# A change to a kernel

A Trainium2 kernel in raw Bass. Each change is traced through the code before it is run; then its result is given, and at the end why.

## The inputs

From the reference program:

~~~python
D_MODEL = 1024
BATCH = 1
SEQ = 256
DEPTH = 1
GRID_W = 64
N_META = 16
EPS = 1e-6
NA_HEADS = 8
NA_HEAD_DIM = 64
NA_WIDTH = NA_HEADS * NA_HEAD_DIM
NA_WIN_H = 8
NA_WIN_W = 16
HG_HEADS = 4
HG_DK = 128
HG_DV = 128
HG_KDIM = HG_HEADS * HG_DK
HG_VDIM = HG_HEADS * HG_DV
HG_CHUNK = 16
D_FF = 4 * D_MODEL
IN_SPLIT = (NA_WIDTH, NA_WIDTH, NA_WIDTH,
            HG_KDIM, HG_KDIM, HG_KDIM, HG_VDIM, HG_VDIM,
            D_MODEL, D_MODEL)
IN_COLS = sum(IN_SPLIT)
DEPTH_2 = 2
CHUNK = 64
POOL_WINDOWS = (2, 4, 8, 16)
POOL_GROUP = D_MODEL // 4
POOL_WIDTH = 4 * POOL_GROUP
SGU_LEN = 128
SGU_HEAD_DIM = 128
SGU_WIDTH = D_MODEL
SGU_HEADS = SGU_WIDTH // SGU_HEAD_DIM
GLA_HEADS = 4
GLA_KW = D_MODEL // 2
GLA_VW = D_MODEL
GLA_DK = GLA_KW // GLA_HEADS
GLA_DV = GLA_VW // GLA_HEADS
GLA_RANK = 16
GLA_TAU = 16.0
SB_HEAD_DIM = 128
SB_WIDTH = D_MODEL
SB_HEADS = SB_WIDTH // SB_HEAD_DIM
SB_QBLOCK = 128
EVEN_IN = sum(EVEN_SIZES)
ODD_IN = sum(ODD_SIZES)
N_ODD = DEPTH_2 // 2
def setup_inputs(seed=0):
    out = dict(first_inputs(seed))
    for name, value in second_inputs(seed + 1).items():
        if name != "x":
            out[name + "_2"] = value
    return out
def setup_inputs(seed=0):
    import zlib
    import numpy as np
    out = dict(_drawn_inputs(seed))
    spreads = {}
    factors = {'hg_norm': 3.026,
     'na_rpb': 6.484,
     'hg_lb_logits': 3.232,
     'pool_scale_2': 4.539,
     'sgu_norm_g_2': 8.0,
     'sgu_b_2': 3.517,
     'gla_gate_b_2': 7.006,
     'gla_norm_g_2': 8.0}
    for name, (base, spread) in spreads.items():
        noise = np.random.default_rng([zlib.crc32(name.encode()), seed]).standard_normal(out[name].shape)
        drawn = base * np.exp(spread * noise) if base else spread * noise
        out[name] = __import__('jax').numpy.asarray(drawn.astype(out[name].dtype))
    for name, factor in factors.items():
        out[name] = (out[name] * factor).astype(out[name].dtype)
    return out
~~~

## The kernel

This version passes the check below. Parts that the changes do not touch are left out, as marked.

~~~python
from contextlib import ExitStack
import numpy as np
import concourse.bass as bass
from concourse import mybir
F32 = mybir.dt.float32
F32R = mybir.dt.float32r
U8 = mybir.dt.uint8
ALU = mybir.AluOpType
ACT = mybir.ActivationFunctionType
AX = mybir.AxisListType
EPS = 1e-6
NRAW = 6
# ... lines 13 to 28 left out
def in_order(cols, parts, two):
    todo = [(i, q) for i in range(cols) for q in range(parts)]
    return sorted(todo, key=lambda iq: (iq[0] // 2, iq[1], iq[0]) if iq[0] < 2 else (iq[0], 0, 0)) if two else todo
BY_TURNS = ("o", "up0", "a", "qk")
def plan():
    out = []
    def mat(name, c0, c1, k0=0, nk=8, w=256, two=False):
        n = 1024 // w
        for i, q in in_order((c1 - c0) // w, nk // n, two):
# ... lines 38 to 46 left out
    mat("w_na_out", 0, 1024, nk=4)
    mat("w_in", 5632, 6144)
    mat("w_hg_out", 0, 1024, nk=4)
# ... lines 50 to 102 left out
SHARE = {n: k for k, names in SHARED.items() for n in names}
class Counts:
    def __init__(self, sem):
        self.sem, self.sems, self.n, self.last, self.value, self.by = sem, {}, {}, {}, {}, {}
# ... lines 107 to 114 left out
    def up(self, name, *events):
        key = SHARE.get(name, name)
        assert self.by.setdefault(key, self.owner) == self.owner, name
        self.n[key] = self.last[name] = self.n.get(key, 0) + 1
        for ev in events:
            assert not self.known or self.value[name, ev] == self.n[key], (name, ev)
            self.value[name, ev] = self.n[key]
        return self.of(name), 1
    def at(self, name, event):
        return self.of(name), self.value[name, event] if self.known else self.value.get((name, event), 1)
    def now(self, name):
        return self.of(name), self.last[name]
    def second(self):
        self.n, self.last, self.known = {}, {}, True
# ... lines 129 to 137 left out
    def wait_ge(self, sem, value):
        if self.reached.get(sem.name, 0) < value:
            self.reached[sem.name] = value
            self.real.wait_ge(sem, value)
# ... lines 142 to 161 left out
    def scalar_tensor_tensor(self, *a, **k):
        return self.real.scalar_tensor_tensor(*a, **k)
# ... lines 164 to 173 left out
class Walk:
# ... lines 175 to 190 left out
    def tiles(self, label, name, c0, c1, start, unit, leave, k0=0, nk=8, width=256, t0=0):
        nb, kn = width // 128, 8 if width == 128 else 4
        for n, q in in_order((c1 - c0) // width, nk // kn, label in BY_TURNS):
# ... lines 194 to 196 left out
            j = self.unit_of[name, k0 + kn * q, c0 + width * n]
            self.feed(j)
            unit(j, kn * q, kn, tiles)
            self.between()
            self.step()
            if kn * (q + 1) == nk:
                leave(tiles)
                self.left |= {(label, t) for t in tiles}
    def rows(self, label, name, c0, c1, start, unit, leave):
        width = min(512, c1 - c0)
        kn = 1024 // width
        for col in range(c0, c1, width):
            start(col - c0)
            for q in range(0, 8, kn):
                j = self.unit_of[name, q, col]
                self.feed(j)
                unit(j, q, kn, width, col - c0)
                self.between()
                if q + kn < 8:
# ... lines 216 to 241 left out
def build(nc, ws, par, cst, msk, xt, xk, biasd, negwd, late, bsd, wtd, crd, out):
# ... lines 243 to 246 left out
    with ExitStack() as ctx:
# ... lines 248 to 252 left out
        up, at, now = c.up, c.at, c.now
# ... lines 254 to 342 left out
        XA = (XAh[:, :, 16:272], XAl[:, :, 16:272])
# ... lines 344 to 396 left out
        def bk(*key):
            return banks[bank_of[key]] if c.known or key in bank_of else banks[0]
        AT_ONCE = ("mlp", "even", "fin", "odd")
        ALONE = ("k", "oo2", "zf", "a", "qk", "glr")
        def tile(label, t, n=256):
            if label in ALONE:
                return bk(label, t)[:, 0:n]
            return bk(label.rstrip("0123") if label[:4] == "down" else label, t // 2)[
                :, 256 * (t % 2):256 * (t % 2) + 256]
# ... lines 406 to 437 left out
        def last_unit(name, k0, c):
            return "unit", unit_of[name, k0, c]
# ... lines 440 to 446 left out
        def halves(a, b):
# ... lines 448 to 467 left out
        def sync_program(e):
            c.start("sp")
            e.dma_start(P[:, :], par).then_inc(one["par"], 16)
            for n in range(3):
                e.dma_start(hK[:, 2 * n:2 * n + 2, :], xk[:, 2 * n:2 * n + 2, :]).then_inc(x_sem[n], 16)
# ... lines 473 to 475 left out
            for i in range(1, len(items)):
                if i == 2:
                    e.dma_start(hK[:, 6:8, :], xk[:, 6:8, :]).then_inc(x_sem[3], 16)
# ... lines 479 to 498 left out
        def tensor_program(e):
# ... lines 500 to 505 left out
            class Banks:
                def __init__(self, base):
                    self.base, self.freed, self.i = base, [()] * 4, 0
                def take(self, *key):
                    while self.freed[self.i % 4] is None:
                        self.i += 1
                    n = self.i % 4
                    self.i += 1
                    for event in self.freed[n]:
                        e.wait_ge(*at(*event))
                    self.freed[n] = None
                    bank_of[key] = self.base + n
                    return banks[self.base + n]
                def give(self, key, *events):
                    self.freed[bank_of[key] - self.base] = events
            main, side = Banks(0), Banks(4)
            def three(dst, a, b, first, last, low_first):
                for n, (i, j) in enumerate([(1, 0), (0, 0), (0, 1)] if low_first else [(0, 1), (0, 0), (1, 0)]):
                    m = e.matmul(dst, a[i], b[j], start=first and n == 0, stop=last and n == 2)
                return m
            def three_wide(dst, a, b, first, last):
                width = dst.shape[1]
                for n, (i, j) in enumerate([(0, 1), (0, 0), (1, 0)]):
                    for c in range(0, width, 256):
                        m = e.matmul(dst[:, c:c + 256], a[i], b[j][:, c:c + 256], start=first and n == 0 and c == 0,
                                     stop=last and n == 2 and c + 256 == width)
                return m
            def two_wide(dst, a, b, first, last):
                width = dst.shape[1]
                for n in range(2):
                    for c in range(0, width, 256):
                        m = e.matmul(dst[:, c:c + 256], a, b[n][:, c:c + 256], start=first and n == 0 and c == 0,
                                     stop=last and n == 1 and c + 256 == width)
                return m
            def t_tiles(label, name, c0, c1, X, ready, freed, k0=0, nk=8, n0=0, n1=256, width=256, xk=0, t0=0,
                        ring_of=lambda t: main):
                if label not in ALONE:
                    t_pairs(label, name, c0, c1, X, ready, freed, main, k0, t0, None, nk, n0, xk)
                    return
                def start(tiles):
                    for t in tiles:
                        ring_of(t).take(label, t)
                def unit(j, q, kn, tiles):
                    if j == 0:
                        e.wait_ge(*at("first_low", 0))
                    else:
                        e.wait_ge(*low_at(j))
                    hi, lo = (x.rearrange("p (k n) -> p k n", n=width) for x in half(j))
# ... lines 554 to 560 stand in the diff
                            e.wait_ge(*at(*event))
                        s = slice(128 * b, 128 * b + 128)
                        last = q + k == nk - 1
                        m = three(bk(label, t)[:, 0:n1 - n0], (hi[:, k, s], lo[:, k, s]),
                                  (X[0][:, xk + q + k, n0:n1], X[1][:, xk + q + k, n0:n1]),
                                  q + k == 0, last, True)
# ... lines 567 to 572 stand in the diff
                w.tiles(label, name, c0, c1, start, unit, leave, k0, nk, width, t0)
            def first(label, name, X, site):
                t_tiles(label, name, 0, 1024, X, unnormed(site), lambda t: [(label + "_scaled", t)], n1=258,
                        ring_of=lambda t: side if t in (4, 5) else main)
            def t_pairs(label, name, c0, c1, X, ready, freed, ring, k0=0, t0=0, group=None, nk=8, n0=0, xk=0):
                base = label if group is None else label[:-1]
                opens, ends = group in (None, 0), group in (None, 3)
                of, cols = (in_halves, both_halves) if X is XU else (lambda x: x, lambda x: x[:, n0:n0 + 256])
                def start(tiles):
                    if opens:
                        ring.take(base, tiles[0] // 2)
                def unit(j, q, kn, tiles):
                    e.wait_ge(*low_at(j))
                    hi, lo = (x.rearrange("p (k n) -> p k n", n=256) for x in half(j))
                    for k in range(4):
                        for event in ready(xk + q + k):
                            e.wait_ge(*at(*event))
                        for b, t in enumerate(tiles):
                            s = slice(128 * b, 128 * b + 128)
                            m = three(of(tile(label, t)), (hi[:, k, s], lo[:, k, s]),
                                      (cols(X[0][:, xk + q + k, :]), cols(X[1][:, xk + q + k, :])),
                                      opens and q + k == 0 and b == 0, ends and q + k == nk - 1 and b == 1, True)
                    m.then_inc(*up("mm", *[("unit", j)] + [(label, t) for t in tiles] * (q + 4 == nk)))
                def leave(tiles):
                    if ends:
                        ring.give((base, tiles[0] // 2), *[event for t in tiles for event in freed(t)])
                w.tiles(label, name, c0, c1, start, unit, leave, k0, nk, t0=t0)
            def t_rows(label, name, c0, c1, X, ready, freed, tokens):
                def start(col):
                    for b in range(len(tokens)):
                        main.take(label, col, b)
                def unit(j, q, kn, width, col):
                    e.wait_ge(*low_at(j))
                    hi, lo = (x.rearrange("p (k n) -> p k n", n=width) for x in half(j))
                    for b, (t0, t1) in enumerate(tokens):
                        for k in range(kn):
                            for event in ready(q + k):
                                e.wait_ge(*at(*event))
                            last = q + k == 7
                            if t0 == META2:
                                e.wait_ge(*at("meta2", 0))
                                m = two_wide(bk(label, col, b)[0:t1 - t0, 0:width], XAh[:, q + k, t0:t1],
                                             (lo[:, k, :], hi[:, k, :]), q + k == 0, last)
                            else:
                                m = three_wide(bk(label, col, b)[0:t1 - t0, 0:width],
                                               (X[0][:, q + k, t0:t1], X[1][:, q + k, t0:t1]),
                                               (hi[:, k, :], lo[:, k, :]), q + k == 0, last)
                            ends = [(label, col, b)] * last + [("unit", j)] * (k == kn - 1 and b == len(tokens) - 1)
                            if ends:
                                m.then_inc(*up("mm", *ends))
# ... lines 623 to 625 left out
                w.rows(label, name, c0, c1, start, unit, leave)
            def square_sum(site, k, *freed):
                if k == 5 or site in AT_ONCE:
                    side.take("sums", site)
# ... lines 630 to 636 left out
            def square_sums(site, last, *freed, todo=((5,), (6, 7))):
                todo = list(todo)
                def go():
                    if todo and last in w.left:
                        for k in todo.pop(0):
# ... lines 642 to 650 left out
            X, XM = XA, (XAh, XAl)
            units = []
            def mean_squares():
                units.append(0)
                if len(units) == 3:
                    sums.clear()
                    e.wait_ge(*at("cleared", 3))
                    ps = side.take("sums", "mix")
# ... lines 659 to 668 left out
            def attention():
                for s in range(10):
                    if s < 8:
                        if s % 2 == 0:
                            pair = [side.take("scores", s + i) for i in range(2)]
# ... lines 674 to 684 left out
                    if 1 <= s <= 8:
                        S, ps = sP[(s - 1) % 3], side.take("turn", s - 1)
# ... lines 687 to 694 left out
                    if 2 <= s <= 9:
                        if s % 2:
                            p = s // 2 - 1
                            ps = side.take("pv", p)
# ... lines 699 to 701 left out
                            for b in range(2):
                                z, n = slice(0, 80) if b else slice(64, 112), slice(128 * b, 128 * b + 128)
# ... lines 704 to 716 left out
            ps = side.take("rcol")
# ... lines 718 to 726 left out
            t_tiles("zb", "w_in", 2560, 3072, X, X_of("mix"), lambda t: [("tanh", ("zb", t))])
            t_tiles("qh", "w_in", 1536, 2048, X, X_of("mix"), lambda t: [("silu", ("qh", t))])
            w.drain()
            def recurrence():
                yield
                def levels(g):
                    for b in LEVELS:
                        yield
                        ps = side.take("level", g, b)
# ... lines 736 to 764 left out
                for hh in range(4):
                    ps = side.take("ro", hh)
# ... lines 767 to 776 left out
                    if hh % 2 == 0:
                        side.take("rsum", hh // 2)
# ... lines 779 to 793 left out
            t_tiles("g20", "w_in", 3584, 5632, X, X_of("mix"), g20_free)
            w.steps = 2
            t_tiles("na", "w_na_out", 0, 1024, (B0h, B0l),
                    lambda k: [("na_high", k), ("na_low", k)], lambda t: [("na_mix", t)], nk=4)
            t_tiles("g20", "w_in", 5632, 6144, X, X_of("mix"), g20_free, t0=16)
            w.drain()
            t_tiles("hg", "w_hg_out", 0, 1024, (B0h, B0l),
                    lambda k: [("hg_high", k - 4), ("hg_low", k - 4)], lambda t: [("hg_mix", t)], nk=4, xk=4)
            square_sums("mlp", ("up0", 1), ("rs", "mlp"), todo=((), (7,)))
# ... lines 803 to 815 left out
            square_sums("even", ("down3", 7), ("rs", "even"), todo=((), (7,)))
# ... lines 817 to 825 left out
            t_rows("vn", "even_in", 2048, 3072, X, X_of("even"), lambda b, col: [("vn", (col, b))], HALVES)
            def pool_product(n):
                j = unit_of["pool_w", 4 * n, 0]
                e.wait_ge(*low_at(j))
                hi, lo = (x.rearrange("p (k n) -> p k n", n=256) for x in half(j))
                for t in range(4 * n, 4 * n + 4):
                    if t % 2 == 0:
                        main.take("pw", t // 2)
                    s, g = slice(128 * (t % 2), 128 * (t % 2) + 128), t // 2
                    for k in range(2):
# ... lines 836 to 838 left out
                        m = three(tile("pw", t), (hi[:, kk, s], lo[:, kk, s]),
                                  (B1h[:, 2 * g + k, 0:256], B1l[:, 2 * g + k, 0:256]), k == 0 and t % 2 == 0,
                                  k == 1 and t % 2 == 1, True)
                    if t % 2:
                        m.then_inc(*up("mm", ("pw", t - 1), ("pw", t), *[("unit", j)] * (t % 4 == 3)))
                        main.give(("pw", t // 2), ("ya0", t - 1), ("ya0", t))
            def sgu():
                for hh in range(8):
                    ps = side.take("sgu", hh)
# ... lines 848 to 856 left out
            t_tiles("ga", "even_in", 3072, 4096, X, X_of("even"), lambda t: [("silu", ("ga", t))])
            sums.clear()
            t_tiles("u", "even_in", 1024, 1536, X, X_of("even"), lambda t: [("zu", t)])
            pool_product(0)
            t_tiles("u", "even_in", 1536, 2048, X, X_of("even"), lambda t: [("zu", t)], t0=4)
            pool_product(1)
            w.drain()
            square_sums("fin", ("u", 7), ("rs", "fin"), todo=((), (7,)))
            t_tiles("gb", "even_in", 4096, 5120, X, X_of("even"), lambda t: [("silu", ("gb", t))])
# ... lines 866 to 868 left out
            square_sums("odd", ("eo1", 7), ("rs", "odd"), todo=((), (7,)))
            t_tiles("eo1", "even_out", 0, 1024, (B1h, B1l), lambda k: [("yb0_high", k), ("yb0_low", k)],
                    lambda t: [("h_eo", (1, t))], k0=8)
            def odd_first():
                for step in range(1, 12):
                    if step == 6:
                        ps = [side.take("lr", g) for g in range(2)]
                        e.wait_ge(*at("glr", 0))
                        e.wait_ge(one["late"], 16)
                        for j in range(2):
                            for g in range(2):
                                rows = slice(32 * g, 32 * g + 32)
# ... lines 881 to 887 left out
            def go_sum(hh):
                if hh % 2 == 0:
                    side.take("gsum", hh // 2)
# ... lines 891 to 893 left out
            def gla():
                for _ in range(5):
                    yield
                for hh in range(4):
                    ps = side.take("gs", hh)
# ... lines 899 to 914 left out
                    ps = side.take("go", hh)
                    e.wait_ge(*at("gla_at", hh))
                    e.wait_ge(*at("gv", (512 * (hh // 2), 1)))
                    for v in range(2):
                        vs = slice(256 * hh + 128 * v, 256 * hh + 128 * v + 128)
# ... lines 920 to 938 left out
            def low_rank(j, q, kn, tiles):
                e.wait_ge(*at("beside", 0))
                w2 = half(j)[0].rearrange("p (k n) -> p k n", n=128)
                for k in range(8):
                    for event in unnormed("odd")(k):
                        e.wait_ge(*at(*event))
# ... lines 945 to 947 left out
                m.then_inc(*up("mm", ("glr", 0), ("unit", j)))
            def low_rank_done(tiles):
                side.give(("glr", 0), ("glr_norm", 0))
            w.tiles("glr", "odd_in", 2048, 2176, lambda tiles: side.take("glr", 0), low_rank, low_rank_done, width=128)
            first("qk", "odd_in", F0, "odd")
            sums.clear()
            t_rows("gv", "odd_in", 1024, 2048, X, X_of("odd"), lambda b, col: [("gv", (col, b))], HALVES)
            w.steps = 2
            t_tiles("gcd", "odd_in", 5136, 7184, X, X_of("odd"), lambda t: [("silu", ("gcd", t))])
            w.drain()
            w.steps = 1
            def breaking(hh):
                j, p = hh % 2, hh // 2
                qq, kk, vv = kqv[p % 3]
                ps = side.take("sz", hh)
# ... lines 963 to 965 left out
                e.matmul(ps[:, 256:384], kk[:, j, 128:256], qq[:, j, 128:256], start=True,
                         stop=True).then_inc(*up("sz", hh))
                side.give(("sz", hh), ("sb_z", hh))
                yield
                ps = side.take("after", hh)
                e.wait_ge(*at("sb_high", hh))
                e.wait_ge(*at("sb_low", hh))
                e.wait_ge(*at("neg", 0))
                hi, lo = slp[hh % 2]
                for n, part in enumerate((lo, hi)):
                    e.matmul(ps[:, 0:384], neg[:, 128:256], part[:, :], start=n == 0, stop=False)
                    m = e.matmul(ps[:, 128:256], neg[:, 0:128], part[:, 256:384], start=False,
                                 stop=n == 1)
                m.then_inc(*up("after", hh))
                side.give(("after", hh), ("sb_sum", hh))
                yield
                ps = side.take("sov", hh)
                e.wait_ge(*at("sb_w", hh))
                e.wait_ge(*at("sb_v", (p, 1)))
                e.matmul(ps[:, 0:256], vv[:, 0, 128 * j:128 * j + 128], zs[hh % 3][:, 0:256], start=True, stop=False)
                e.matmul(ps[:, 128:256], vv[:, 1, 128 * j:128 * j + 128], zs[hh % 3][:, 256:384], start=False,
                         stop=True).then_inc(*up("sov", hh))
                side.give(("sov", hh), ("yb1", hh))
                yield
            for p in range(4):
                t_tiles(f"sq{p}", "odd_in", 2064 + 256 * p, 2320 + 256 * p, X, X_of("odd"),
                        lambda t: [("sb_q", 2 * p + t)])
                t_tiles(f"sk{p}", "odd_in", 3088 + 256 * p, 3344 + 256 * p, X, X_of("odd"),
                        lambda t: [("sb_k", 2 * p + t)])
                t_rows(f"sv{p}", "odd_in", 4112 + 256 * p, 4368 + 256 * p, X, X_of("odd"),
                       lambda b, col: [("sb_v", (p, b))], HALVES)
                w.side.append(in_turn(breaking(2 * p), breaking(2 * p + 1)))
# ... lines 998 to 1005 stand in the diff
                        e.wait_ge(*at("sq_add", ("out", 5)))
                    else:
                        e.wait_ge(*at("sq", ("out", 6) if k == 6 else ("out", 7, b)))
                    e.matmul(bk("sums", ("out", b))[:, n], cst_("ones"), sq_of("out", 0 if k == 5 else k)[:, n],
                             start=k == 5, stop=k == 7).then_inc(*up("sums", ("out", k, b)))
            def first_six():
                if ("oo1", 5) in w.left:
                    sums.clear()
                    last_sum(5)
            sums.append(first_six)
# ... lines 1016 to 1023 stand in the diff
            tables = []
            def table(name):
                if tables[-1:] != [name]:
                    e.preload_act_table_set(name)
                    tables.append(name)
            def feed_for(j):
                for i, u, it in feed.until(j + 1 + LEAD):
                    if it[0] == "m":
                        e.wait_ge(*landed(i))
                        if u >= NSPLIT:
                            e.wait_ge(*at("mm", ("unit", u - NSPLIT)))
                        if u == 0:
                            e.copy(half(u)[0][:, 512:1024], slot(i)[:, 512:1024]).then_inc(*up("high", u))
                        else:
                            e.copy(half(u)[0], slot(i)).then_inc(*up("high", u))
            w = Walk(unit_of, feed_for, nothing)
            class Ring:
                def __init__(self, n):
                    self.freed, self.i = [()] * n, 0
                def take(self):
                    while self.freed[self.i % len(self.freed)] is None:
                        self.i += 1
                    n = self.i % len(self.freed)
                    self.i += 1
                    for event in self.freed[n]:
                        e.wait_ge(*at(*event))
                    self.freed[n] = None
                    return n
                def give(self, n, *events):
                    self.freed[n] = events
            squares, thr = Ring(4), Ring(2)
            def tiles(label, name, c0, c1, leave, **k):
                w.tiles(label, name, c0, c1, nothing, nothing, leave, **k)
            def tanh_of(label, t, ps, event):
                n = thr.take()
                e.wait_ge(*at("mm", (label, t)))
                e.activation(th[n][:, 0:ps.shape[1]], ps, ACT.Tanh, scale=0.5).then_inc(*up("tanh", event))
                th_at[event] = n
# ... lines 1062 to 1068 left out
            def to(label, dst, name, event, scale=None, n=256):
                def leave(ts):
                    for t in ts:
                        e.wait_ge(*at("mm", (label, t)))
                        if scale is None:
                            e.copy(dst(t), tile(label, t, n)).then_inc(*up(name, event(t)))
                        else:
                            e.mul(dst(t), tile(label, t, n), scale(t)).then_inc(*up(name, event(t)))
                return leave
            def square(site, k, event, scale=1.0):
                n = squares.take()
                e.wait_ge(*at(*event))
# ... lines 1081 to 1095 left out
            def unnormed_high(site, dst, k, event, scale):
                e.wait_ge(*at(*event))
# ... lines 1098 to 1102 left out
            def shifted_high(site, layer, k):
                e.wait_ge(*at("xn", (site, k)))
                e.wait_ge(*at("mm", xa_end[site]))
# ... lines 1106 to 1174 left out
            def v_out(col):
                for b in range(3):
                    e.wait_ge(*at("mm", ("v", 0, b)))
# ... lines 1178 to 1180 left out
            def meta_rows(label, N, M):
                def leave(col):
                    for b in range(3):
                        d, n = (M[:, :], 32) if b == 0 else (N[:, b - 1, :], 128)
                        e.wait_ge(*at("mm", (label, col, b)))
# ... lines 1186 to 1209 left out
            def recurrence():
                yield
                def levels(g):
# ... lines 1213 to 1216 left out
                    last = None
                    for b in LEVELS:
                        if 0 < b < 256:
                            fh, bh, kfh, kbh, xh, yh = (halves(z, b) for z in (
# ... lines 1221 to 1224 left out
                            else:
                                e.wait_ge(*at("f_up", (g, last)))
                                e.wait_ge(*at("k_up", (g, last)))
                            e.wait_ge(*at("level", (g, last)))
# ... lines 1229 to 1232 left out
                        last = b
# ... lines 1234 to 1244 left out
                for hh in range(4):
                    n = squares.take()
# ... lines 1247 to 1268 left out
            def g20(ts):
                for t in ts:
# ... lines 1271 to 1274 left out
                    e.wait_ge(*at("mm", ("g20", t)))
# ... lines 1276 to 1278 left out
            tiles("na", "w_na_out", 0, 1024, nothing, nk=4)
            tiles("g20", "w_in", 5632, 6144, g20, t0=16)
            w.drain()
            def mixed(ts):
                for t in ts:
                    e.wait_ge(*at("mixed", t))
                    e.wait_ge(*at("mm", xa_end["x2"]))
                    e.copy(XAh[:, t, 16:272], gna[:, t, :]).then_inc(*up("x2_high", t))
            tiles("hg", "w_hg_out", 0, 1024, mixed, nk=4)
# ... lines 1288 to 1295 left out
            def up_to(label, g):
                def leave(ts):
                    for t in ts:
                        n = thr.take()
                        e.wait_ge(*at("mm", (label, t)))
# ... lines 1301 to 1303 left out
                    for t in ts:
                        m = u_slots.take()
# ... lines 1306 to 1309 left out
                        e.wait_ge(*at("mm", u_end[g]))
# ... lines 1311 to 1328 left out
            def down_out(ts):
                for t in ts:
                    if t == 0:
                        e.wait_ge(*at("gain", 0))
                        e.wait_ge(*at("mm", b_end["xu", "even"]))
# ... lines 1334 to 1362 left out
            def pool_side():
                for g in range(4):
                    for _ in range(3 + g // 2):
                        yield
                    for n in range(2):
                        e.wait_ge(*at("pf", g))
                        e.wait_ge(*at("mm", b_end["p"]))
                        e.copy(B1h[:, 2 * g + n, 0:256], pf[g % 2][:, n, :]).then_inc(*up("p_high", 2 * g + n))
            w.side.append(pool_side())
            def straight(label, dst):
                def leave(col):
                    for b in range(2):
                        e.wait_ge(*at("mm", (label, col, b)))
# ... lines 1376 to 1400 left out
            def pool_product(n):
                feed_for(unit_of["pool_w", 4 * n, 0])
                for t in range(4 * n, 4 * n + 4):
                    e.wait_ge(*at("ya0", t))
                    e.wait_ge(*at("mm", b_end["ya0"]))
# ... lines 1406 to 1411 left out
            def yb0_high(t):
                e.wait_ge(*at("yb0", t))
                e.wait_ge(*at("mm", b_end["yb0"]))
# ... lines 1415 to 1429 left out
            def eo_out(ts):
                for t in ts:
                    if t == 0:
                        e.wait_ge(*at("mm", b_end["xu", "odd"]))
# ... lines 1434 to 1467 left out
            def gla():
                a1, a2, a3, ki = ([flat(wide(x, g)) for g in range(2)] for x in (A1, A2, A3, KI))
                def growing(g):
                    e.wait_ge(*at("scan", g))
                    e.activation(a1[g], a3[g], ACT.Exp, scale=1.0 / 16).then_inc(*up("decay", ("up", g)))
                    e.activation(flat(wide(dl, g)),
                                 wide(A3, g).rearrange("p h (c t) -> p (h c) t", t=64)[:, :, 63:64].rearrange(
                                     "p c o -> p (c o)"), ACT.Exp, scale=1.0 / 16).then_inc(*up("decay", ("ends", g)))
# ... lines 1476 to 1488 left out
                for hh in range(4):
                    yield
                    yield
                    ns = [squares.take() for v in range(2)]
# ... lines 1493 to 1511 left out
                for j in range(8):
# ... lines 1513 to 1515 left out
                    e.wait_ge(*at("mm", b_end["ya1"]))
# ... lines 1517 to 1556 left out
            def late_high(hh):
                e.wait_ge(*at("yb1", hh))
                e.wait_ge(*at("mm", b_end["yb1"]))
                e.copy(B1h[:, hh, 0:256], vt_of("yb1", hh)[:, 0:256]).then_inc(*up("yb1_high", hh))
            for p in range(4):
                qq, kk, vv = kqv[p % 3]
                def sb_to(label, dst, name, scale):
                    def leave(ts):
                        for t in ts:
                            e.wait_ge(*at("mm", (label, t)))
# ... lines 1567 to 1570 left out
                def sb_rows(col):
                    for b in range(2):
                        e.wait_ge(*at("mm", (f"sv{p}", 0, b)))
# ... lines 1574 to 1582 left out
            def oo_out(ts):
                for t in ts:
                    if t == 7:
                        n = squares.take()
# ... lines 1587 to 1596 left out
            tiles("oo2", "odd_out", 768, 1024, oo_out, k0=8, t0=6)
            e.wait_ge(*at("xn", ("odd", 7)))
            for b in range(2):
                n = slice(128 * b, 128 * b + 128)
# ... lines 1601 to 1605 left out
        def vector_program(e):
            c.start("dve")
            feed = Feed(items)
            def feed_for(j):
                for i, u, it in feed.until(j + 1 + AHEAD):
                    if it[0] == "m":
                        e.wait_ge(*at("high", u))
                        hi, lo = half(u)
                        c = slice(512 if u == 0 else 0, 1024)
                        e.tensor_tensor(lo[:, c], slot(i)[:, c], hi[:, c].bitcast(F32), ALU.subtract).then_inc(
                            *up("low", u))
                        if it[5] == 128:
                            hi, lo = (z.rearrange("p (k n) -> p k n", n=16)[:, 1::2, :] for z in (hi, lo))
                            e.wait_ge(*now("low"))
                            e.tensor_copy(hi, lo).then_inc(*up("beside", 0))
# ... lines 1621 to 1638 left out
            def take_vt(*key):
                n = vnext[0] % 3
                vnext[0] += 1
                for event in vfreed[n]:
                    e.wait_ge(*at(*event))
                vt_at[key] = n
                return vt[n]
            def free_vt(key, *events):
                vfreed[vt_at[key]] = events
            def low(dst, v, high, name, event):
                e.wait_ge(*at(*high))
                e.tensor_tensor(dst[1], v, dst[0].bitcast(F32), ALU.subtract).then_inc(*up(name, event))
# ... lines 1651 to 1658 left out
            def shifted_tokens(site, layer, gain, rs, step):
# ... lines 1660 to 1664 left out
                for k in MADE[site].get(step, ()):
                    e.wait_ge(*at("rs", site))
                    if k < 3:
                        for event in vfreed[k]:
                            e.wait_ge(*at(*event))
# ... lines 1670 to 1678 left out
            def times_norm(label, t, dst, rs):
                e.wait_ge(*at("mm", (label, t)))
# ... lines 1681 to 1685 left out
            for k in range(8):
# ... lines 1687 to 1690 left out
                if k == 0:
                    e.wait_ge(*at("first_high", 0))
                    hi, lo = half(0)
                    e.tensor_tensor(lo[:, 0:512], slot(0)[:, 0:512], hi[:, 0:512].bitcast(F32), ALU.subtract).then_inc(
# ... lines 1695 to 1741 left out
            def silu_of(label, t, dst, event):
                e.wait_ge(*at("tanh", (event[0], event[1] | 1)))
                e.scalar_tensor_tensor(dst, th_of(event)[:, 0:256], 1.0, tile(label, t), ALU.add,
                                       ALU.mult).then_inc(*up("silu", event))
            def k_out(ts):
                for t in ts:
                    e.wait_ge(*at("mm", ("k", t)))
                    e.wait_ge(*at("rs", "mix"))
                    e.tensor_tensor(kT[:, t, 0:272], bk("k", t)[:, 0:272], rsK[:, 0:272], ALU.mult).then_inc(*up("kT", t))
            def q_out(ts):
                for t in ts:
                    e.wait_ge(*at("mm", ("q", t)))
# ... lines 1754 to 1781 left out
            def attention():
# ... lines 1783 to 1790 left out
                def score(hh):
# ... lines 1792 to 1798 left out
                    e.tensor_reduce(nm[:, 0:2], S[:, :].rearrange("p (b n) -> p b n", b=2), AX.X, ALU.max,
# ... lines 1800 to 1828 left out
            def gates(label, d, f_, k_):
                def leave(ts):
                    o = 16 if d == 0 else 0
                    for t in ts:
# ... lines 1833 to 1835 left out
                        todo = [(f_[:, t, :], tt[:, o:o + 256], "fb", "fa"), (k_[:, t, :], tt[:, o:o + 256], "nkc", "kc")]
                        if d == 0:
                            todo += [(fm[:, 0, t, :], tt[:, 0:16], "fb", "fa"), (fm[:, 1, t, :], tt[:, 0:16], "nkc", "kc")]
                        for dst, x, by, plus in todo:
# ... lines 1840 to 1852 left out
            def recurrence():
                yield
                def levels(g):
# ... lines 1856 to 1858 left out
                    for b in LEVELS:
                        if b == 0:
                            e.tensor_tensor(Xl[g][:, :, :], KF, KB, ALU.add).then_inc(*up("xl", g))
                        elif b < 256:
                            fh, bh, tf, tb = (halves(z, b) for z in (F_, B_, TF[:, :, :], TB[:, :, :]))
# ... lines 1864 to 1917 left out
            def na_mix(ts):
                for t in ts:
                    e.wait_ge(*at("mm", ("na", t)))
# ... lines 1921 to 1923 left out
            tiles("na", "w_na_out", 0, 1024, na_mix, nk=4)
            tiles("g20", "w_in", 5632, 6144, g20, t0=16)
            w.drain()
            def hg_mix(ts):
                for t in ts:
                    e.wait_ge(*at("mm", ("hg", t)))
# ... lines 1930 to 1938 left out
            tiles("hg", "w_hg_out", 0, 1024, hg_mix, nk=4)
            def add_to_h(label, name, event, scale):
                def leave(ts):
                    for t in ts:
                        ps = tile(label, t)
                        e.wait_ge(*at("mm", (label, t)))
                        e.scalar_tensor_tensor(h[:, t, 16:272], ps, scale(t), h[:, t, 16:272], ALU.mult,
                                               ALU.add).then_inc(*up(name, event(t)))
# ... lines 1947 to 1952 left out
            def up_low(g):
                def leave(ts):
                    for t in ts:
                        hi, lo = u_parts(g)
                        low((hi[:, t, 0:256], lo[:, t, 0:256]), u2_of(g, t)[:, :], ("u_high", (g, t)), "u_low", (g, t))
                return leave
            def down_out(ts):
                for t in ts:
                    v = take_vt("down", t)
                    e.wait_ge(*at("mm", ("down3", t)))
# ... lines 1963 to 2025 left out
            def late(name, j, n):
                hi, lo = (B0, B1)[n]
                low((hi[:, j, 0:256], lo[:, j, 0:256]), vt_of(name, j)[:, 0:256], (name + "_high", j),
# ... lines 2029 to 2047 left out
            def pool_product(n):
                feed_for(unit_of["pool_w", 4 * n, 0])
                for t in range(4 * n, 4 * n + 4):
                    v = take_vt("ya0", t)
                    e.wait_ge(*at("mm", ("pw", t)))
# ... lines 2053 to 2059 left out
            def gated_u(ts):
                for t in ts:
                    e.wait_ge(*at("mm", ("u", t)))
# ... lines 2063 to 2083 left out
            gate1 = lambda t: adaT[:, 1, 16 + t:17 + t]
# ... lines 2085 to 2108 left out
            def odd_first():
                for step in range(1, 12):
                    if step == 4:
                        e.wait_ge(*at("mm", ("glr", 0)))
# ... lines 2113 to 2141 left out
            def gla():
                a1, a2, q, k, ki = ([flat(wide(x, g)) for g in range(2)] for x in (A1, A2, gq, gk, KI))
                def queries(g):
                    z = wide(A3, g)[:, :, 63:64]
                    ends = bass.AP(z.tensor, z.offset, [list(z.ap[0]), [64, 8], [0, 64]])
                    e.wait_ge(*at("scan", g))
                    e.tensor_tensor(wide(A2, g).rearrange("p h (c t) -> p (h c) t", t=64), ends,
# ... lines 2149 to 2216 left out
            def breaking(hh):
# ... lines 2218 to 2223 left out
                hi, lo = slp[hh % 2]
                e.wait_ge(*at("sb_high", hh))
                e.tensor_tensor(lo[:, :], l[:, :], hi[:, :].bitcast(F32), ALU.subtract).then_inc(*up("sb_low", hh))
                yield
                e.wait_ge(*at("after", hh))
                e.tensor_tensor(z[:, :], bk("after", hh)[:, 0:384], z[:, :], ALU.add).then_inc(*up("sb_sum", hh))
                dz = z[:, :].rearrange("p (a c) -> p a c", c=128)[:, 0::2, :]
                e.wait_ge(*now("sb_sum"))
                e.tensor_tensor(dz, dz, bc(cst_("negsb"), [[0, 2], [1, 128]]), ALU.add).then_inc(*up("sb_masked", hh))
                yield
                v = take_vt("yb1", hh)
                e.wait_ge(*at("sov", hh))
                e.wait_ge(*at("silu", ("gcd", 8 + hh)))
                e.scalar_tensor_tensor(v[:, 0:256], bk("sov", hh)[:, 0:256], 0.5, gd[:, hh, :], ALU.mult,
                                       ALU.mult).then_inc(*up("yb1", hh))
                free_vt(("yb1", hh), ("yb1_low", hh))
                owed.append(hh)
                if len(owed) > 1:
                    late("yb1", owed.pop(0), 1)
                yield
            for p in range(4):
                tiles(f"sq{p}", "odd_in", 2064 + 256 * p, 2320 + 256 * p, nothing)
                tiles(f"sk{p}", "odd_in", 3088 + 256 * p, 3344 + 256 * p, nothing)
                rows(f"sv{p}", "odd_in", 4112 + 256 * p, 4368 + 256 * p)
                w.side.append(in_turn(breaking(2 * p), breaking(2 * p + 1)))
            e.wait_ge(*at("ada_out", (1, 2)))
            tiles("oo0", "odd_out", 0, 1024, add_to_h("oo0", "h_oo", lambda t: (0, t), gate1))
            w.drain()
            while owed:
                late("yb1", owed.pop(0), 1)
            for t in range(8):
                e.wait_ge(*at("h_oo", (0, t)))
# ... lines 2256 to 2263 stand in the diff
            tiles("oo2", "odd_out", 768, 1024, last_pair, k0=8, t0=6)
            e.wait_ge(*now("h_oo"))
            e.tensor_scalar(gc[:, 7, :], h[:, 7, 16:272], par_("final_g", 7), None, ALU.mult).then_inc(*up("gained7", 0))
            for g in range(4):
                b, k = g // 2, 4 * (g % 2)
                n = slice(128 * b, 128 * b + 128)
                e.wait_ge(*at("rs", ("out", b)))
                e.wait_ge(*at("gained", min(k + 3, 6)))
                if k:
                    e.wait_ge(*at("gained7", 0))
                e.tensor_tensor(go2[:, b, k:k + 4, :], gc[:, k:k + 4, n], bc(rsB[:, n], [[0, 4], [1, 128]]),
                                ALU.mult).then_inc(*up("out", g))
        def gpsimd_program(e):
            c.start("pool")
            w = Walk(unit_of, nothing, nothing)
            def tiles(label, name, c0, c1, leave=nothing, **k):
                w.tiles(label, name, c0, c1, nothing, nothing, leave, **k)
            def rows(label, name, c0, c1):
                w.rows(label, name, c0, c1, nothing, nothing, nothing)
            def squares(*sites):
                def leave(ts):
                    for site in sites:
                        for t in ts:
                            if 1 <= t < (8 if site in AT_ONCE else 6):
                                a, b = sq_of(site, 0), sq_of(site, t)
                                e.wait_ge(*at("sq", (site, t)))
                                if t > 1:
                                    e.wait_ge(*at("sq_add", (site, t - 1)))
                                e.tensor_tensor(a[:, 0:256], a[:, 0:256], b[:, 0:256], ALU.add).then_inc(
                                    *up("sq_add", (site, t)))
                return leave
            def scaled(n):
                for _ in range(n):
                    yield
# ... lines 2298 to 2332 left out
            def recurrence():
# ... lines 2334 to 2344 left out
                def levels(g):
# ... lines 2346 to 2351 left out
                    last = None
                    for b in LEVELS:
                        if 0 < b < 128:
                            kfh, kbh, tf, tb = (halves(z, b) for z in (KF, KB, TF[:, :, :], TB[:, :, :]))
                            if b == 1:
                                e.wait_ge(*at("xl", g))
                            else:
                                e.wait_ge(*at("f_up", (g, last)))
# ... lines 2360 to 2364 left out
                        last = b
# ... lines 2366 to 2380 left out
            tiles("na", "w_na_out", 0, 1024, nk=4)
            tiles("g20", "w_in", 5632, 6144, t0=16)
            w.drain()
            tiles("hg", "w_hg_out", 0, 1024, nk=4)
# ... lines 2385 to 2425 left out
            def gla():
                def far(g):
# ... lines 2428 to 2432 left out
                    e.wait_ge(*at("decay", ("ends", g)))
# ... lines 2434 to 2481 left out
            tiles("oo2", "odd_out", 768, 1024, k0=8, t0=6)
        sq_at, th_at, u_at, vt_at = {}, {}, {}, {}
        def sq_of(*key):
            return sq[sq_at.get(key, 0)]
        def th_of(event):
            return th[th_at.get(event, 0)]
        def u2_of(*key):
            return u2[u_at.get(key, 0)]
        def vt_of(*key):
            return vt[vt_at.get(key, 0)]
# ... lines 2492 to 2529 left out
def kernel(**inputs):
# ... lines 2531 to 2539 left out
    for n, it in enumerate(items):
        if it[0] == "m":
            _, name, k, nk, c, w = it
            ws[n] = mats[name][128 * k:128 * (k + nk), c:c + w].reshape(nk, 128, w).transpose(1, 0, 2).reshape(128, -1)
# ... lines 2544 to 2564 left out
    for b in range(2):
        for j, key in enumerate(keys[b]):
            if key >= 0:
                q = slice(128 * b, 128 * b + 128)
                dc = np.clip(col[key] - col[q], -15, 15) + 15
                bias[:, :, 208 * b + j] = x["na_rpb"][0][:, row[key] - row[q] + 7, dc].T
                first = np.clip(col[q] - 8, 0, 48)
                negw[:, 208 * b + j] = np.where((col[key] >= first) & (col[key] < first + 16), 0.0, -1e30)
# ... lines 2573 to 2578 left out
    arrays = {"ws": ws, "par": par, "cst": cst, "msk": msk, "xt": xt, "xk": xt[:, :, own], "bias": bias, "negw": negw, "late": late,
# ... lines 2580 to 2589 left out
~~~

## The check

Each version is built for the chip and then run in the instruction-level simulator with its race detector on. The run must end, and the outputs must be finite and agree with the reference within bounds. A version can fail by a data race, a semaphore race, a deadlock, NaN or inf, wrong values, a read of memory that it has not written, or a refusal by the build. The simulator fills memory that was never written with NaN and refuses most reads of bytes that still belong to an earlier tile.

## Change 1, to the kernel above

~~~diff
--- before.py
+++ after.py
@@ -554,7 +554,8 @@
                     todo = [(k, b, t) for k in range(kn) for b, t in enumerate(tiles)]
                     if label == "oo2":
                         todo.sort(key=lambda z: z[1])
-                    for k, b, t in todo:
+                    split = todo[kn:] if label == "oo2" and q + kn == nk else []
+                    for k, b, t in todo[:len(todo) - len(split)]:
                         if j == 0 and k == 2 and b == 0:
                             e.wait_ge(*low_at(j))
                         for event in ready(xk + q + k):
@@ -567,6 +568,16 @@
                         ends = [(label, t)] * last + [("unit", j)] * (k == kn - 1 and b == len(tiles) - 1)
                         if ends:
                             m.then_inc(*up("mm", *ends))
+                    for half_of in range(2) if split else ():
+                        n = slice(128 * half_of, 128 * half_of + 128)
+                        for k, b, t in split:
+                            for event in ready(xk + q + k):
+                                e.wait_ge(*at(*event))
+                            s = slice(128 * b, 128 * b + 128)
+                            m = three(bk(label, t)[:, n], (hi[:, k, s], lo[:, k, s]),
+                                      (X[0][:, xk + q + k, n], X[1][:, xk + q + k, n]),
+                                      False, half_of == 1 and k == kn - 1, True)
+                        m.then_inc(*up("mm", *[(label, 7, half_of)] + [("unit", j)] * half_of))
                 def leave(tiles):
                     for t in tiles:
                         ring_of(t).give((label, t), *freed(t))
@@ -998,8 +1009,8 @@
             t_tiles("oo0", "odd_out", 0, 1024, (B0h, B0l), lambda k: [("ya1_high", k), ("ya1_low", k)],
                     lambda t: [("h_oo", (0, t))])
             w.drain()
-            def last_sum(k):
-                for b in range(2):
+            def last_sum(k, halves=(0, 1)):
+                for b in halves:
                     n = slice(128 * b, 128 * b + 128)
                     if k == 5:
                         side.take("sums", ("out", b))
@@ -1016,8 +1027,9 @@
             for label, c0, c1 in (("oo1", 0, 768), ("oo2", 768, 1024)):
                 t_tiles(label, "odd_out", c0, c1, (B1h, B1l), lambda k: [("yb1_high", k), ("yb1_low", k)],
                         lambda t: [("h_oo", (1, t))], k0=8, t0=c0 // 128)
-            for k in (6, 7):
-                last_sum(k)
+            for b in range(2):
+                last_sum(6, (b,))
+                last_sum(7, (b,))
         def scalar_program(e):
             c.start("act")
             feed = Feed(items)
@@ -2256,8 +2268,8 @@
             tiles("oo1", "odd_out", 0, 768, add_to_h("oo1", "h_oo", lambda t: (1, t), gate1), k0=8)
             def last_pair(ts):
                 add_to_h("oo2", "h_oo", lambda t: (1, t), gate1)(ts[:-1])
-                e.wait_ge(*at("mm", ("oo2", 7)))
                 for b in range(2):
+                    e.wait_ge(*at("mm", ("oo2", 7, b)))
                     x = h[:, 7, 16 + 128 * b:144 + 128 * b]
                     e.scalar_tensor_tensor(x, tile("oo2", 7)[:, 128 * b:128 * b + 128], gate1(7), x, ALU.mult,
                                            ALU.add).then_inc(*up("h_oo", (1, 7, b)))
~~~

### Trace

1. The diff, in order.
 - `split = todo[kn:] if label == "oo2" and q + kn == nk else []`: takes the second half of the work list out of the main loop for the last unit of `oo2`.
 - The new `for half_of` block: issues those matmuls in 128-column halves into `bk(label, t)[:, n]`, and increments `mm` under `("oo2", 7, 0)`, then under `("oo2", 7, 1)` plus the unit.
 - `last_sum(k, halves=(0, 1))`: takes a selectable token half.
 - The final loop: order becomes (6,0), (7,0), (6,1), (7,1) on the `sums` banks and the `sums` semaphore.
 - `last_pair` on VectorE: one wait on `("oo2", 7)` becomes a wait on `("oo2", 7, b)` before each half's read.

2. Which work is split? The call has c0=768, c1=1024, t0=6, nk=8 and width 256, so kn = 4 and one column group holds tiles 6 and 7, with q = 0 and 4. At q=0, q+kn = 4, which is not 8, so `split` is empty and all eight entries run at full width. At q=4, `todo` sorted by b is (0,0,6), (1,0,6), (2,0,6), (3,0,6), (0,1,7) ... (3,1,7). `todo[4:]` is exactly the four entries of tile 7, and the main loop gets the first four. The list slicing is sound.

3. Accumulation flags. For tile 7 the first matmul at q=0, k=0 has start true over columns 0:256 of its bank, so later writes find the bits set. The split matmuls pass `first=False`, and they add into columns 0:128 and 128:256. For k = 0..3 each half adds q+k = 4..7, three products each, so 12 matmuls per half. Across both halves every column receives each k once, so the sum is complete. `stop` is raised only on the last matmul of half 1. The Trainium skill's PSUM page says the last flag has no observable effect and that a synchronised read of a partial sum is allowed. Half 0 read without its own stop is not a value fault.

4. Are the weights and operands legal? `hi[:, k, s]` is 128 columns of the same half buffer. The moving slice is `X[0][:, k, n]` with n = 0:128 or 128:256, the same dtype as before; `breaking` already issues 128-column moving operands. The `ready` events for yb1_high and yb1_low are waited for each k, in both halves. That closes the operand side.

5. Event names. Does anything still ask for `("oo2", 7)` under `mm`? The main loop now registers only `("oo2", 6)` at k=3, b=0. The printed `last_pair` no longer asks for it. `add_to_h(...)(ts[:-1])` asks for `("oo2", 6)`, which exists. ScalarE's `oo_out` body at t == 7 is left out, lines 1587 to 1596, so its waits cannot be read. The unit event comes on half 1, after the last read of that weight slot, as a reuser of it would need. In the main loop `("unit", j)` needs b == 1, so at q=4 it is never added twice.

6. VectorE against TensorE on tile 7's bank. `oo2` is in `ALONE`, so `tile("oo2", 7)` is `bk("oo2", 7)[:, 0:256]`: one bank, 1 KiB of its 2 KiB, all 128 partitions. Both column halves lie in that bank. TensorE order at q=4:
 - four k of tile 6, increment `("oo2", 6)`;
 - 12 matmuls into columns 0:128, increment `("oo2", 7, 0)`, say value V;
 - 12 matmuls into columns 128:256, increment V+1.
 VectorE order: wait for tile 6, add tile 6; b=0: wait mm >= V, read columns 0:128; b=1: wait mm >= V+1, read columns 128:256.

7. Does anything hold TensorE's second half until VectorE has read the first? Between the increment to V and the next matmul stand only the `ready(q + k)` waits of the second half. Those are the same events already met in the first half, and `wait_ge` skips values already reached. None of these waits names `h_oo (1, 7, 0)`. So at V, TensorE goes straight on writing columns 128:256 while VectorE is released to read columns 0:128.

8. Do disjoint columns excuse it? The PSUM page of the Trainium skill says a TensorE write with a VectorE read in the same bank and 32-partition quadrant collides even at disjoint columns. Here all four quadrants are shared. Could VectorE be busy past the second half? Its preceding work is one 256-column add for tile 6, released 12 matmuls earlier; nothing printed forces it to be late, and a late arrival would not be an ordering. Before the change a single wait on `("oo2", 7)` stood after every matmul of the tile, so all writes preceded both reads. The same kernel holds `silu_of` on even tiles until `tanh` of `event[1] | 1`, which keeps ScalarE and VectorE off a shared pair bank. The new pair of accesses has no such line.

9. Tile 6's read against tile 7's writes: `start` takes separate banks for 6 and 7 in the `main` ring, so no conflict arises there.

10. The `sums` reordering. `last_sum(5)` still takes both `("out", b)` banks before the final loop, since its default covers both halves. The new order waits sq (out,6), then (out,7,0), then (out,6) again, which is skipped, then (out,7,1). Does any wait need a later TensorE action? Sq (out,7,0) rests on h_oo (1,7,0), which rests on mm V, issued before. There is no cycle. The two halves accumulate in different banks, so a reader of half 0's finished sum does not meet half 1's writes. Event values are recounted in the new issue order.

11. Forecast. The new sums order, the flags, the event names printed and the weight release all hold. The failure is an unordered VectorE read and TensorE write on `oo2` tile 7's bank, open on every schedule and likely to overlap. It should be reported as a PSUM bank conflict, ahead of any value difference.

Verdict before the run: it fails with a data race (chance of passing: 7 in 100).

### Result

The version failed with a data race.

~~~text
PsumBankConflict: PSUM bank conflict (core 0): DVE READ(bank2) and the earlier PE WRITE(bank2) both use PSUM bank 2, partitions 0-31, and nothing orders them: the earlier instruction is PE instruction #6673 and engine DVE is only synchronized with PE instructions through #6670.
Prior Instruction I-8282 :  PE Matmult out=[dt.float32@bank2_set+128:[[512, 128], [1, 128]]] in=[dt.float32r@B1l_set+1152:[[2112, 128], [1, 128]], dt.float32r@wh_set+3328:[[5280, 128], [1, 128]]] start_tensor_calc=False stop_tensor_calc=False tile_size=(128, 128) tile_position=(0, 0) 
Current Instruction I-12204 : DVE TensorScalarPtr wait:S[s_mm]>=286 out=[dt.float32@h_set+1920:[[2176, 128], [1, 128]]] in=[dt.float32@bank2_set:[[512, 128], [1, 128]], dt.float32@adaT_set+47:[[48, 128], [1, 1]], dt.float32@h_set+1920:[[2176, 128], [1, 128]]] op0=AluOpType.mult reverse0=False op1=AluOpType.add reverse1=False apply_transpose=False is_tensor_scalar_addr=False is_scalar_tensor_tensor=True is_tensor_tensor_scan=False negate_second_output=False  update:S[s_h_oo]++1
~~~

## Trying a fix

Steps 6 to 8 found it: DVE's half-0 read of bank 2 at `s_mm` 286 covers PE only through #6670, while #6673 already writes half 1 (`+128`). The second half must wait for `h_oo` event `(1, 7, 0)`; the early first-half release stays.

~~~diff
--- before.py
+++ after.py
@@ -571,4 +571,6 @@
                     for half_of in range(2) if split else ():
                         n = slice(128 * half_of, 128 * half_of + 128)
+                        if half_of:
+                            e.wait_ge(*at("h_oo", (1, 7, 0)))
                         for k, b, t in split:
                             for event in ready(xk + q + k):
~~~

The wait puts every half-1 write after VectorE's half-0 read of the same bank; the half-1 read already waits for the last matmul. VectorE's half-0 add needs only the increment that precedes the wait, so no cycle appears, and the next `h_oo` increment for tile 7 comes after the wait. The remaining risk is a fault in the left-out lines of ScalarE's square or the reordered sums, which the stop may have hidden. Chance of passing: 90 in 100.

The patched version stopped with an error in the simulator.

~~~text
RuntimeError: Attempt to read from psum tensor bank2 but that data is in the middle of an accumulation group. 
~~~

### A second try, on top of the first

The run no longer reports the `PsumBankConflict`, but the first patch fell short: ordering the read was not enough. The new message refuses a read of `bank2` inside an open accumulation group. Tile 7 starts one group at `q + k == 0` over columns 0:256, and the change raises `stop` only for `half_of == 1 and k == kn - 1`, after VectorE has read half 0. Step 3 passed that as harmless. A stop on half 0 alone would leave half 1 adding, with no start, to a closed group; no printed code does that. A repair needs one complete group per half. A bank per half supplies it, makes the `h_oo` wait needless, and lets half 1 run beside the half-0 read. `main` has a third bank, freed by `oo1`; both units of tile 7 must then be split.

~~~diff
--- before.py
+++ after.py
@@ -546,4 +546,6 @@
                     for t in tiles:
                         ring_of(t).take(label, t)
+                    if label == "oo2":
+                        ring_of(8).take(label, 8)
                 def unit(j, q, kn, tiles):
                     if j == 0:
@@ -555,5 +557,5 @@
                     if label == "oo2":
                         todo.sort(key=lambda z: z[1])
-                    split = todo[kn:] if label == "oo2" and q + kn == nk else []
+                    split = todo[kn:] if label == "oo2" else []
                     for k, b, t in todo[:len(todo) - len(split)]:
                         if j == 0 and k == 2 and b == 0:
@@ -571,14 +573,12 @@
                     for half_of in range(2) if split else ():
                         n = slice(128 * half_of, 128 * half_of + 128)
-                        if half_of:
-                            e.wait_ge(*at("h_oo", (1, 7, 0)))
                         for k, b, t in split:
                             for event in ready(xk + q + k):
                                 e.wait_ge(*at(*event))
                             s = slice(128 * b, 128 * b + 128)
-                            m = three(bk(label, t)[:, n], (hi[:, k, s], lo[:, k, s]),
+                            m = three(bk(label, t + half_of)[:, n], (hi[:, k, s], lo[:, k, s]),
                                       (X[0][:, xk + q + k, n], X[1][:, xk + q + k, n]),
-                                      False, half_of == 1 and k == kn - 1, True)
-                        m.then_inc(*up("mm", *[(label, 7, half_of)] + [("unit", j)] * half_of))
+                                      q + k == 0, q + k == nk - 1, True)
+                        m.then_inc(*up("mm", *[(label, 7, half_of)] * (q + kn == nk) + [("unit", j)] * half_of))
                 def leave(tiles):
                     for t in tiles:
@@ -2274,5 +2274,5 @@
                     e.wait_ge(*at("mm", ("oo2", 7, b)))
                     x = h[:, 7, 16 + 128 * b:144 + 128 * b]
-                    e.scalar_tensor_tensor(x, tile("oo2", 7)[:, 128 * b:128 * b + 128], gate1(7), x, ALU.mult,
+                    e.scalar_tensor_tensor(x, tile("oo2", 7 + b)[:, 128 * b:128 * b + 128], gate1(7), x, ALU.mult,
                                            ALU.add).then_inc(*up("h_oo", (1, 7, b)))
             tiles("oo2", "odd_out", 768, 1024, last_pair, k0=8, t0=6)
~~~

Each half now starts and stops its own group in its own bank, and VectorE reads it only after that stop, so both messages lose their ground. The third bank is one that `oo1` has given back, guarded by its `h_oo` events. The extra `mm` increment at q = 0 is counted for later events. What remains is a left-out reader of tile 7's second half in the old bank, or a fault in the reordered sums. Chance of passing: 87 in 100.

The patched version passed the check.

The run confirms that with a bank and a group per half neither refusal returns; the patched version was not run on a chip. It cures the fault and keeps the change. It gives up one more `main` bank, and tile 7's first unit is split too. No hunk was tested alone. "A repair needs one complete group per half" is unproven: a stop on half 0 beside the `h_oo` wait was not tried.

## Why change 1 failed

Two rules decide the case. By the Trainium skill's PSUM page, TensorE and VectorE may not use one bank and 32-partition quadrant at the same time, disjoint columns included. Before the change, the one wait on `("oo2", 7)` put both reads after every matmul of the tile.

The second fault showed only once the read was ordered. The simulator refuses a read of data whose accumulation group is still open, and half 0 had no stop of its own. The same old wait came after the stop of the tile's last matmul, so it covered this as well. This is a rule of the check: by the PSUM page the stop flag has no observable effect on the chip, which allows a synchronised read of a partial sum.

A run on a chip would be spoiled when the unordered accesses overlap: the PSUM page gives `PSUM_COLLISION` and mostly wrong data for the reader. Not run on a chip.

The trace in hindsight. The forecast was right about the data race. Steps 6 to 8 decided it. The recount of step 2 (four entries of tile 7) and of step 3 (12 matmuls per half) holds. Step 3 is right that the missing stop is no value fault, but step 11 was wrong to count the flags among the things that hold: once the conflict was ordered away, the simulator refused the read inside the open group. Step 5 left ScalarE's `oo_out` body open; since the build finished and the simulator ran, no lookup of a missing event stopped it. The values at the output were not reached in the failing runs; the patched version keeps the new `sums` order of step 10 and passes.

To carry over. When a wait on a finished PSUM tile is split so that a reader starts on some columns early, check whether the matmuls still to come write the same bank and quadrants with nothing that orders them against the read, since disjoint columns do not separate TensorE from VectorE or ScalarE. For the simulator, check also whether the accumulation group that the reader meets has been stopped.
